# A change to a kernel

A Trainium2 kernel in Tile. Each change is traced through the code before it is run; then its result is given, and at the end why.

## The inputs

From the reference program:

~~~python
D_MODEL = 1024
BATCH = 1
SEQ = 512
DEPTH = 2
GRID_W = 64
CTX_LEN = 256
HEAD_DIM = 64
N_HEADS_A = 8
N_KV_A = 2
N_HEADS_B = 8
N_KV_B = 2
BRANCH_WIDTH = 512
CONV_K = 3
WINDOW = 128
Q_BLOCK = 128
N_BRANCH = 3
N_EXPERTS = 16
EXPERT_HIDDEN = 1024
CAPACITY_FACTOR = 2
ROPE_BASE = 10000.0
EPS = 1e-6
NEG_INF = -1e30
KV_A = N_KV_A * HEAD_DIM
KV_B = N_KV_B * HEAD_DIM
KV_END = 2 * KV_A + 2 * KV_B
OFF_QA = KV_END
OFF_QB = OFF_QA + N_HEADS_A * HEAD_DIM
OFF_CONV = OFF_QB + N_HEADS_B * HEAD_DIM
OFF_GATE = OFF_CONV + 3 * BRANCH_WIDTH
PROJ_WIDTH = OFF_GATE + N_BRANCH * D_MODEL
DEPTH_2 = 1
A_HEAD_DIM = 64
A_HEADS_PER_GROUP = 4
A_GROUPS = ((128, 1), (512, 4), (2048, 16))
A_HEADS = A_HEADS_PER_GROUP * len(A_GROUPS)
A_WIDTH = A_HEADS * A_HEAD_DIM
A_OUT = A_HEADS_PER_GROUP * A_HEAD_DIM
A_ROT_DIM = A_HEAD_DIM // 4
A_ROPE_THETA = 500000.0
B_HEADS = 8
B_NOPE = 64
B_ROPE = 32
B_QK = B_NOPE + B_ROPE
B_V = 64
B_Q_RANK = 512
B_KV_RANK = 256
B_ROPE_THETA = 10000.0
def setup_inputs(seed=0):
    out = dict(first_inputs(seed))
    for name, value in second_inputs(seed + 1).items():
        if name != "x":
            out[name + "_2"] = value
    return out
def setup_inputs(seed=0):
    import zlib
    import numpy as np
    out = dict(_drawn_inputs(seed))
    spreads = {}
    factors = {'g_mix': 3.532,
     'g_ffn': 4.627,
     'qg_a': 8.0,
     'kg_a': 8.0,
     'qg_b': 8.0,
     'kg_b': 8.0,
     'sink_b': 8.0,
     'b_gate_2': 64.0,
     'mla_q_norm_2': 22.68,
     'norm_mix_pre_2': 6.072,
     'mla_kv_norm_2': 8.0,
     'w_o_a_2': 3.127,
     'norm_mix_post_2': 8.0,
     'norm_mlp_pre_2': 8.0,
     'norm_mlp_post_2': 21.702}
    for name, (base, spread) in spreads.items():
        noise = np.random.default_rng([zlib.crc32(name.encode()), seed]).standard_normal(out[name].shape)
        drawn = base * np.exp(spread * noise) if base else spread * noise
        out[name] = __import__('jax').numpy.asarray(drawn.astype(out[name].dtype))
    for name, factor in factors.items():
        out[name] = (out[name] * factor).astype(out[name].dtype)
    return out
~~~

## The kernel

This version passes the check below. Parts that the changes do not touch are left out, as marked.

~~~python
from contextlib import ExitStack
import numpy as np
import concourse.bass as bass
import concourse.tile as tile
from concourse import mybir
F32 = mybir.dt.float32
F32R = mybir.dt.float32r
BF16 = mybir.dt.bfloat16
U32 = mybir.dt.uint32
AF = mybir.ActivationFunctionType
ALU = mybir.AluOpType
AX = mybir.AxisListType.X
PSUM = bass.MemoryType.PSUM
DRAM = bass.MemoryType.DRAM
D = 1024
KD = 8
TL = 512
TC = 256
NE = 16
EPS = 1e-6
MASKED = -(2.0 ** 100)
def shape_constants():
# ... lines 23 to 51 left out
    lat = (r // 64) == (e % 2)
# ... lines 53 to 56 left out
class Kernel:
    def __init__(self, tc, ins, out, dbg=None, stop=None):
        self.tc, self.nc, self.A, self.out = tc, tc.nc, ins, out
        self.dbg = dbg or {}
        self.background, self.later = [], []
        self.ticks, self.period, self.r, self.rp = 0, 1, {}, None
        self.route, self.aff = {}, {}
        self.dbufs = None
        self.stop = stop
    def dump(self, name, ap):
        if name in self.dbg:
            if ap.dtype == F32R:
                ap = ap.bitcast(F32)
            self.nc.sync.dma_start(self.dbg[name], ap)
    def mm3(self, ps, wh, wl, xh, xl, first, last):
        mm = self.nc.tensor.matmul
        mm(ps, wh, xh, start=first, stop=False)
        mm(ps, wh, xl, start=False, stop=False)
        mm(ps, wl, xh, start=False, stop=last)
    def weights(self, parts, n=1024):
# ... lines 77 to 79 left out
        raw = wp.tile([128, 1024], F32, name="raw", tag="raw", bufs=nraw)
        for dst, src in parts:
            nc.sync.dma_start(dst(raw), src)
        h = wp.tile([128, 1024], F32R, name="wh", tag="wh", bufs=nw)
# ... lines 84 to 97 left out
    def fm(self, W, nk, c0, ncol, xh, xl, T, consume, heads=False):
        for g in range(0, ncol, 256):
            gw = min(256, ncol - g)
            nj = gw // 128
            ps = [self.pd.tile([128, 512], F32, name="d", tag="d", bufs=self.dbufs) for _ in range(nj)]
            for ch in range(0, nk, 4):
                ck = min(4, nk - ch)
                if heads:
                    h, l = self.load_w_heads(W, c0 + g, gw)
                else:
                    h, l = self.load_w(W, ch, ck, c0 + g, gw)
                for jj in range(nj):
                    js = slice(jj * 128, jj * 128 + 128)
                    for k in range(ck):
                        self.mm3(ps[jj][:, :T], h[:, k, js], l[:, k, js], xh[:, ch + k, :], xl[:, ch + k, :],
                                 ch + k == 0, ch + k == nk - 1)
                    if ch + ck == nk:
                        consume(g // 128 + jj, ps[jj][:, :T])
                yield
    def accumulators(self, n):
        ps = [self.pd.tile([128, 512], F32, name="d", tag="d", bufs=self.dbufs) for _ in range(min(n, self.nd))]
        return ps + [self.po.tile([128, 512], F32, name="o", tag="o") for _ in range(n - len(ps))]
    def tm(self, W, nk, c0, ncol, xh, xl, T, consume, load=None):
        nt = T // 128
        per = 1024 // ncol
        load = load or self.load_w
        chunks = [(ch, min(per, nk - ch)) for ch in range(0, nk, per)]
        def product(t, ps, ch, ck, h, l):
            ts = slice(t * 128, t * 128 + 128)
            for k in range(ck):
                self.mm3(ps[:, :ncol], xh[:, ch + k, ts], xl[:, ch + k, ts], h[:, k, :], l[:, k, :],
                         ch + k == 0, ch + k == nk - 1)
        if len(chunks) <= 2:
            ws = [load(W, ch, ck, c0, ncol) for ch, ck in chunks]
            for t in range(nt):
                ps = self.pd.tile([128, 512], F32, name="d", tag="d", bufs=self.dbufs)
                for (ch, ck), (h, l) in zip(chunks, ws):
                    product(t, ps, ch, ck, h, l)
                self.flush(3)
                self.later.append([3, consume(t, ps[:, :ncol])])
                if t % 2:
                    yield
            return
        ps = self.accumulators(nt)
        for ch, ck in chunks:
            h, l = load(W, ch, ck, c0, ncol)
            for t in range(nt):
                product(t, ps[t], ch, ck, h, l)
            if ch + ck < nk:
                yield
        self.flush()
        for t in range(nt):
            self.later.append([2, consume(t, ps[t][:, :ncol])])
        yield
    def flush(self, keep=0):
# ... lines 153 to 164 left out
    def do(self, *gens):
        for g in gens:
            for _ in g:
                self.tick()
    def weave(self, dense, att, ratio):
        def step(gen, other):
            try:
                c = next(gen)
            except StopIteration:
                return False
            if gen is dense:
                self.tick()
            while c is not None and not c():
                assert step(other, gen)
            return True
        due, live = 0.0, True
        while step(dense, att):
            due += ratio
            while live and due >= 1:
                due -= 1
                live = step(att, dense)
        while step(att, dense):
            pass
    def rstd(self, r, s, n):
        nc = self.nc
        m = s.shape[1]
        nc.vector.tensor_scalar(r, s, 1.0 / n, EPS, ALU.mult, ALU.add)
        nc.gpsimd.tensor_tensor(r, r, self.mhalf[:, :m], ALU.pow)
    def spread(self, r, T):
        nc = self.nc
        ps = self.pd.tile([128, 512], F32, name="rps", tag="d", bufs=self.dbufs)
        for t in range(T // 128):
            dg = self.sp.tile([128, 128], F32, name="diag", tag="diag", bufs=2)
            nc.vector.tensor_scalar(dg, self.ident, r[:, t:t + 1], None, ALU.mult)
            nc.tensor.matmul(ps[:, t * 128:t * 128 + 128], self.ones, dg, start=True, stop=True)
        rb = (self.rp or self.tp).tile([128, T], F32, name="nr", tag="rstd" if self.rp is None else f"rstd{T}", bufs=1)
        nc.scalar.activation(rb, ps[:, :T], AF.Copy)
        return rb
    def norm(self, x, nk, T, n):
        nc = self.nc
        acc = None
        for k in range(nk):
            sq = self.tp.tile([128, T], F32, name="nsq", tag="tmp", bufs=5)
            nc.scalar.activation(sq, x[:, k, :], AF.Square)
            if acc is None:
                acc = sq
            else:
                nc.vector.tensor_add(acc, acc, sq)
        nt = T // 128
        ps = self.pd.tile([128, 512], F32, name="nps", tag="d", bufs=self.dbufs)
        for t in range(nt):
            nc.tensor.matmul(ps[:, t:t + 1], acc[:, t * 128:t * 128 + 128], self.ones[:, 0:1], start=True, stop=True)
        r = self.sp.tile([128, 4], F32, name="nrc", tag="nrc", bufs=2)
        self.rstd(r[:, :nt], ps[:, :nt], n)
        return self.spread(r, T)
    def split(self, h, l, x):
        self.nc.scalar.activation(h, x, AF.Copy)
        self.nc.vector.tensor_sub(l, x, h)
    def norm_split(self, x, nk, T, A, B, h, l, r=None):
        nc = self.nc
        if r is None:
            r = self.norm(x, nk, T, nk * 128)
        for k in range(nk):
            t = self.tp.tile([128, T], F32, name="xn", tag="tmp", bufs=5)
            nc.vector.scalar_tensor_tensor(t, x[:, k, :], A[:, k:k + 1], r, ALU.mult, ALU.mult)
            if B is None:
                self.split(h[:, k, :], l[:, k, :], t)
            else:
                nc.scalar.activation(h[:, k, :], t, AF.Identity, bias=B[:, k:k + 1])
                nc.vector.scalar_tensor_tensor(l[:, k, :], t, B[:, k:k + 1], h[:, k, :].bitcast(F32), ALU.add,
                                               ALU.subtract)
    def gained(self, x, A, h, l):
        nc = self.nc
        for k in range(x.shape[1]):
            nc.scalar.activation(h[:, k, :], x[:, k, :], AF.Copy, scale=A[:, k:k + 1])
            nc.vector.scalar_tensor_tensor(l[:, k, :], x[:, k, :], A[:, k:k + 1], h[:, k, :].bitcast(F32), ALU.mult,
                                           ALU.subtract)
    def column_rstd(self, x, r):
        nc = self.nc
        T = x.shape[2]
        acc = None
        for k in range(x.shape[1]):
            sq = self.tp.tile([128, T], F32, name="nsq", tag="tmp", bufs=5)
            nc.scalar.activation(sq, x[:, k, :], AF.Square)
            if acc is None:
                acc = sq
            else:
                nc.vector.tensor_add(acc, acc, sq)
        ps = self.pd.tile([128, 512], F32, name="nps", tag="d", bufs=self.dbufs)
# ... lines 254 to 259 stand in the diff
            self.nc.tensor.matmul(ps[:, i:i + 1], a, self.ones[:, 0:1], start=True, stop=True)
    def rows_to_cols(self, rows, n, name):
        nc = self.nc
        ps = self.pd.tile([128, 512], F32, name="cps", tag="d", bufs=self.dbufs)
        nc.tensor.transpose(ps[:, :n], rows[:n, :], self.ident[:n, :n])
        c = self.cp.tile([128, n], F32, name=name, tag=name)
        nc.vector.tensor_copy(c, ps[:, :n])
        return c
    def constants(self):
        nc, A, cp = self.nc, self.A, self.cp
        self.ident = cp.tile([128, 128], F32, name="ident")
        nc.sync.dma_start(self.ident, A["k_ident"])
        self.identr = cp.tile([128, 128], F32R, name="identr")
        nc.vector.tensor_copy(self.identr, self.ident)
        self.identb = cp.tile([128, 128], BF16, name="identb")
        nc.vector.tensor_copy(self.identb, self.ident)
        self.ones = cp.tile([128, 128], F32, name="ones")
        nc.vector.memset(self.ones, 1.0)
        self.mhalf = cp.tile([128, 8], F32, name="mhalf")
        nc.vector.memset(self.mhalf, -0.5)
        self.mask = self.load_masks(cp, 0, 2)
    def load_masks(self, pool, lo, hi):
        nc = self.nc
        m = pool.tile([128, hi - lo, 128], BF16, name="mask")
        for i in range(lo, hi):
            f = self.sp.tile([128, 128], F32, name="mf", tag="diag", bufs=2)
            nc.gpsimd.dma_start(f, self.A["k_mask"][:, i, :])
            nc.vector.tensor_copy(m[:, i - lo, :], f)
        return m
    def load_layer_vectors(self, l):
        nc, A = self.nc, self.A
        rows = self.tp.tile([128, 512], F32, name="rows", tag="hn", bufs=4)[:, :128]
        def ld(r0, ap, n):
            nc.scalar.dma_start(rows[r0:r0 + n, :], ap)
        v = lambda ap: ap.rearrange("(r p) -> r p", p=128)
        ld(0, v(A["b_ada"][l]), 48)
        ld(48, v(A["g_mix"][l]), 8)
        ld(56, v(A["g_ffn"][l]), 8)
        ld(64, A["conv_w"][l].rearrange("j (r p) -> (j r) p", p=128), 12)
        n = 76
        if l == 0:
            ld(76, v(A["c"][0]), 8)
            ld(84, v(A["c_ctx"]), 8)
            n = 92
        return self.rows_to_cols(rows, n, f"vec{l}")
    def silu_cond(self, vec):
        nc = self.nc
        cs = self.cp.tile([128, 8, 2], F32, name="cs")
        for i in range(2):
            nc.scalar.activation(cs[:, :, i], vec[:, 76 + 8 * i:84 + 8 * i], AF.Silu)
        cst = self.cp.tile([128, 8, 4], F32R, name="cst")
        nc.scalar.activation(cst[:, :, 0:2], cs, AF.Copy)
# ... lines 312 to 323 left out
    def drain(self):
        while self.background:
            self.step()
    def ada(self, l, pieces):
        nc = self.nc
        W = self.A["w_ada"][l]
        vec, mod = self.vec[l], self.mod[l]
        for p in pieces:
            s = self.tp.tile([128, 32], F32, name="asum", tag="asum", bufs=2)
            for q in range(4):
                ps = self.pd.tile([128, 512], F32, name="d", tag="d", bufs=self.dbufs)[:4, :256]
                for ch in range(0, 8, 4):
                    h, lo = self.load_w(W, ch, 4, p * 1024 + q * 256, 256)
# ... lines 337 to 360 left out
    def load_transposed(self, src, T, dst):
# ... lines 362 to 365 left out
        for t in range(nt):
            xts.append(self.xt.tile([128, 1024], F32, name="xtok"))
# ... lines 368 to 404 left out
    def head_norm(self, xv, H, gain, t):
        nc, tp = self.nc, self.tp
        W = H * 64
        view = lambda a: a[:, :W].rearrange("p (h d) -> p h d", d=64)
        sq = view(tp.tile([128, 512], F32, name="hsq", tag="hn", bufs=4))
# ... lines 410 to 413 left out
        n = view(tp.tile([128, 512], F32, name="hn", tag="hn", bufs=4))
# ... lines 415 to 425 left out
    def kv_consume(self, gain, kT, V):
        nc = self.nc
        def consume(t, ps):
            raw = self.tp.tile([128, 512], F32, name="kvraw", tag="hn", bufs=4)[:, :256]
# ... lines 430 to 452 left out
    def q_consume(self, gain, qT):
        nc = self.nc
        def consume(t, ps):
            raw = self.tp.tile([128, 512], F32, name="qraw", tag="hn", bufs=4)[:, :256]
# ... lines 457 to 476 left out
        p = self.pp.tile([128, s1 - s0], F32, name="prob", tag="prob", bufs=4)
# ... lines 478 to 486 left out
        pt = self.pt.tile([128, 512], F32, name="ppt", tag="t")
# ... lines 488 to 504 left out
    def attend(self, i, g, qT, kT, V, ckT, cV, lat, sink, oh, ol):
        nc = self.nc
        window = sink is not None
        tiles = [] if not lat else ([t for t in (i - 1, i, i + 1) if 0 <= t < 4] if window else list(range(4)))
        nl = len(tiles) * 128
        s0 = 512 - nl
        qs = slice(i * 128, i * 128 + 128)
        probs = []
        for h in range(4):
            S = self.ps.tile([128, 1024], F32, name="S", tag="S")
# ... lines 515 to 535 left out
    def conv(self, l, xh, xl, T, oh, ol):
        nc = self.nc
        W = self.A["w_in"][l]
        off = 1536
        cw = self.vec[l][:, 64:76]
        for hf in range(2):
            keep = {}
# ... lines 543 to 563 left out
    def branch(self, l, b, xh, xl, T, o, md, g0=0, g1=1024):
# ... lines 565 to 599 left out
    def mixer(self, l, lat, xh, xl, x_dram, md, gd, kvc, sink, xpool, h2d, row0, xL=None):
# ... lines 601 to 604 left out
        W = self.A["w_in"][l]
        kv = {}
# ... lines 607 to 612 left out
            kT = [self.ap.tile([128, 2, T], F32R, name="kT", tag="kT", bufs=3) for _ in range(2)]
            V = [self.ap.tile([128, nt, 128], F32R, name="V", tag="V", bufs=3) for _ in range(2)]
# ... lines 615 to 633 left out
        done = set()
# ... lines 635 to 662 left out
        mh = self.hx.tile([128, 8, T], F32R, name="mh", tag="xh")
        ml = self.hx.tile([128, 8, T], F32R, name="ml", tag="xl")
        self.do(self.last_branch(l, 1, T, ob, gd, md, mh, ml))
        xn = xpool.tile([128, 8, T], F32, name="xn", tag="x")
        if lat:
            self.drain()
# ... lines 669 to 672 left out
            xo = self.tp.tile([128, T], F32, name="xo", tag="tmp", bufs=5)
# ... lines 674 to 679 left out
    def ffn_input(self, l, lat, T, x, h2d, row0):
# ... lines 681 to 683 left out
        A, B = self.mcol(l, i, 4), self.mcol(l, i, 3)
# ... lines 685 to 691 left out
        for hf in range(2):
# ... lines 693 to 701 left out
        acc = self.tp.tile([128, 512], F32, name="acc", tag="oj", bufs=1)[:, :T]
        lg = self.po.tile([128, 512], F32, name="o", tag="o")[:, :nt * NE].rearrange("p (t e) -> p t e", e=NE)
        def put(j):
            sq = acc if j == 0 else self.tp.tile([128, 512], F32, name="sq", tag="tmp", bufs=5)[:, :T]
# ... lines 706 to 713 left out
            ps = self.ps.tile([128, 1024], F32, name="S", tag="S")
# ... lines 715 to 731 left out
                    ps = self.pt.tile([128, 512], F32, name="hpt", tag="t")
# ... lines 733 to 735 left out
                    tok = self.tp.tile([128, 512], F32, name="tok", tag="big", bufs=4)
# ... lines 737 to 748 left out
        pt = self.pd.tile([128, 512], F32, name="apt", tag="d", bufs=self.dbufs)
# ... lines 750 to 768 left out
        pt = self.pd.tile([128, 512], F32, name="rpt", tag="d", bufs=self.dbufs)
# ... lines 770 to 776 left out
        nc, cp = self.nc, self.cp
        rm = cp.tile([128, 2, NE], F32, name="rm", tag="rm")
        nc.sync.dma_start(rm, self.A["k_rows"])
        t = cp.tile([128, 2, NE], F32, name="slot", tag="slot")
# ... lines 781 to 794 left out
    def experts(self, l, xL, xCd, h2d):
        nc, A = self.nc, self.A
        both = l == 0
        with ExitStack() as es:
            P = lambda n, b, **k: self.pool(es, n, b, **k)
# ... lines 800 to 850 left out
                        yl[nm, hl] = yp.tile([128, 1024], F32R, name=nm + "hl"[hl], tag=nm[:2] + "hl"[hl], bufs=bufs)
# ... lines 852 to 916 left out
            self.drain()
            if both:
                nc.sync.dma_start(xCd, xC)
    def pool(self, es, n, b=1, **k):
        if k.get("space") is not DRAM:
            k["reuse_waits"] = "tile"
        return es.enter_context(self.tc.tile_pool(name=n, bufs=b, **k))
# ... lines 924 to 926 left out
        self.tp, self.sp = self.pool(es, "tmp", 2), self.pool(es, "small", 4)
        self.pd, self.ps = self.pool(es, "pd", d, space=PSUM), self.pool(es, "ps", 1, space=PSUM)
        self.pt, self.po = self.pool(es, "pt", t, space=PSUM), self.pool(es, "po", 1, space=PSUM)
    def attention_pools(self, es, **k):
        self.ap, self.pp, self.hp = self.pool(es, "at", **k), self.pool(es, "pp", 2, **k), self.pool(es, "hp", 2, **k)
    def first_block(self):
        nc, A = self.nc, self.A
        dp = self.dp
# ... lines 935 to 942 left out
        self.vec, self.mod = {}, {}
# ... lines 944 to 946 left out
        for l in range(2):
            first = l == 0
            with ExitStack() as es:
# ... lines 950 to 952 left out
                with ExitStack() as e1:
# ... lines 954 to 970 left out
                    lh = self.hx.tile([128, 8, TL], F32R, name="hh", tag="xh")
                    ll = self.hx.tile([128, 8, TL], F32R, name="hl", tag="xl")
                    with ExitStack() as e2:
                        if first:
# ... lines 975 to 985 left out
                            hx = self.pool(e2, "hx0")
                            hh, hl = (hx.tile([128, 8, TC], F32R, name="hC" + c) for c in "hl")
                        else:
                            xc0 = self.op.tile([128, 8, TC], F32, name="xC", tag="o")
                            nc.sync.dma_start(xc0, xCd)
                            hh, hl = (self.ap.tile([128, 8, TC], F32R, name="hC" + c, tag="qT", bufs=2) for c in "hl")
# ... lines 992 to 1012 left out
                if first:
                    with ExitStack() as e1:
# ... lines 1015 to 1018 left out
                        hh = self.hx.tile([128, 8, TC], F32R, name="hh", tag="xh")
                        hl = self.hx.tile([128, 8, TC], F32R, name="hl", tag="xl")
# ... lines 1021 to 1025 left out
                        self.drain()
# ... lines 1027 to 1057 left out
    def turn_heads(self, src, dst, n):
        nc = self.nc
        for lo in range(0, n, 4):
            hi = min(n, lo + 4)
            w = src(lo).shape[1]
            pt = self.pt.tile([128, 512], F32, name="tpt", tag="t")
            for i in range(lo, hi):
                c = (i - lo) * 128
                nc.tensor.transpose(pt.bitcast(F32R)[:w, c:c + 128], src(i), self.identr)
            p = pt[:w, :(hi - lo) * 128].rearrange("p (i f) -> p i f", f=128)
            if lo == 0:
                nc.scalar.activation(dst(lo, hi), p, AF.Copy)
            else:
                nc.vector.tensor_copy(dst(lo, hi), p)
    def dilated_heads(self, jp, hh, hl, pool, r, r8, parts):
        nc = self.nc
        W = self.A["w_in_2"]
        if "k" in parts:
            self.heads2 = (pool.tile([128, 6, TL], F32R, name="qT2", tag="qT2"),
                           pool.tile([128, 6, 2, TL], F32R, name="kT2", tag="kT2"),
                           pool.tile([128, 4, 3, 4, 64], F32R, name="V2", tag="V2"))
        qT, kT, V = self.heads2
        def rotated(t, ps, scale):
            raw = self.tp.tile([128, 512], F32, name="draw", tag="hn", bufs=4)[:, :384]
# ... lines 1082 to 1092 left out
        def k(t, ps):
            v = rotated(t, ps, r)
            for c in range(0, 6, 2):
# ... lines 1096 to 1100 left out
                dst = kT[:, c:c + 2, :, t * 128:t * 128 + 128].rearrange("p h x f -> p (h x) f")
                self.turn_heads(lambda i: hl_[:, i].rearrange("p a d -> p (a d)"), lambda lo, hi: dst, 4)
        def val(t, ps):
            raw = self.tp.tile([128, 512], F32, name="vraw", tag="hn", bufs=4)[:, :384]
# ... lines 1105 to 1108 left out
        for nm in parts:
# ... lines 1110 to 1112 left out
            if nm == "v":
                ps.append(self.pt.tile([128, 512], F32, name="vps", tag="t"))
            else:
                ps.append(self.ps.tile([128, 1024], F32, name="S", tag="S"))
# ... lines 1117 to 1128 left out
        pt = self.pt.tile([128, 512], F32, name="ppt", tag="t")
# ... lines 1130 to 1140 left out
    def join_head(self, o, par, oh, ol, turned=False):
        nc = self.nc
        m, c = slice(64 * par, 64 * par + 64), slice(64 - 64 * par, 128 - 64 * par)
        f = self.tp.tile([128, 512], F32, name="oj", tag="oj", bufs=1)
        nc.scalar.activation(f[m], o[c], AF.Copy)
        nc.vector.tensor_add(f[m], f[m], o[m])
        f, oh, ol = f[m], oh[m], ol[m]
        if turned:
            f = f.rearrange("p (c j) -> p c j", c=4)
            oh, ol = (a.rearrange("p (j c) -> p c j", c=4) for a in (oh, ol))
        nc.scalar.activation(oh, f, AF.Copy)
        nc.vector.tensor_sub(ol, f, oh)
    def dilated_attend(self, par, qT, kT, V, oh, ol, ready):
        nc = self.nc
        probs = []
        for c in range(4):
            cs = slice(c * 128, c * 128 + 128)
            S = self.ps.tile([128, 1024], F32, name="S", tag="S")
# ... lines 1159 to 1164 left out
            probs.append(self.softmax_head(S, 0, 768, None))
            yield
        yield ready
        o = self.po.tile([128, 512], F32, name="o", tag="o")
        for n in range(6):
            g, k0 = (0, n * 128) if n < 4 else (n - 3, 512 + (n - 4) * 128)
            blocks = [p[:, k0:k0 + 128] for p in probs]
            vs = [V[:, n if g == 0 else c, g, par * 2:par * 2 + 2].rearrange("p a d -> p (a d)") for c in range(4)]
# ... lines 1173 to 1175 left out
        self.join_head(o, par, oh, ol, True)
        yield
    def gate2(self, a, hh, hl, rb, gd):
        nc = self.nc
        def put(j, ps):
            g = self.tp.tile([128, TL], F32, name="g2", tag="tmp", bufs=5)
            nc.vector.tensor_mul(g, ps, rb)
            nc.scalar.activation(g, g, AF.Tanh, scale=0.5, bias=self.hb[:, a * 8 + j:a * 8 + j + 1])
            nc.sync.dma_start(gd[a][:, j, :], g)
        return self.fm(self.A["w_in_2"], 8, 3104 + a * 1024, 1024, hh, hl, TL, put)
    def mla_latents(self, hh, hl, r, vec, kpe, rq, rk, ld):
        nc, W = self.nc, self.A["w_in_2"]
        for c0, n, off, rr in ((2304, 4, 24, rq), (2816, 2, 28, rk)):
            acc = self.tp.tile([128, TL], F32, name="lacc", tag="lacc", bufs=1)
            def put(j, ps):
                sq = self.tp.tile([128, TL], F32, name="lsq", tag="tmp", bufs=5) if j else acc
                nc.scalar.activation(sq, ps, AF.Square)
                if j:
                    nc.vector.tensor_add(acc, acc, sq)
                h, l = (self.tp.tile([128, TL], F32R, name="lt", tag="tmp", bufs=5) for _ in range(2))
                g = vec[:, off + j:off + j + 1]
                nc.scalar.activation(h, ps, AF.Copy, scale=g)
                nc.vector.scalar_tensor_tensor(l, ps, g, h.bitcast(F32), ALU.mult, ALU.subtract)
                nc.sync.dma_start(ld[0][:, off - 24 + j, :], h.bitcast(F32))
                nc.sync.dma_start(ld[1][:, off - 24 + j, :], l.bitcast(F32))
            yield from self.fm(W, 8, c0, n * 128, hh, hl, TL, put)
            ps = self.pd.tile([128, 512], F32, name="lps", tag="d", bufs=self.dbufs)
            for t in range(4):
                nc.tensor.matmul(ps[:, t:t + 1], acc[:, t * 128:t * 128 + 128], self.ones[:, 0:1], start=True, stop=True)
            nc.vector.tensor_mul(rr, ps[:, :4], r)
            nc.vector.tensor_mul(rr, rr, r)
            self.rstd(rr, rr, n * 128)
            nc.vector.tensor_mul(rr, rr, r)
            yield
        ps = self.pd.tile([128, 512], F32, name="d", tag="d", bufs=self.dbufs)
        h, l = self.load_w(W, 0, 8, 3072, 32)
        for k in range(8):
            self.mm3(ps[:32, :], h[:, k], l[:, k], hh[:, k, :], hl[:, k, :], k == 0, k == 7)
        kr = self.tp.tile([128, 512], F32, name="kr", tag="tmp", bufs=5)
        nc.scalar.activation(kr[:32], ps[:32, :], AF.Copy)
        pt = self.pd.tile([128, 512], F32, name="kpt", tag="d", bufs=self.dbufs)
        for t in range(4):
            nc.tensor.transpose(pt[:, t * 32:t * 32 + 32], kr[:32, t * 128:t * 128 + 128], self.ident[:32, :32])
        nc.vector.tensor_mul(kpe, pt[:, :128].rearrange("p (t d) -> p t d", d=32), r[:, :, None].to_broadcast([128, 4, 32]))
# ... lines 1220 to 1231 stand in the diff
            nc.vector.tensor_sub(x[:, 1], v, x[:, 0])
            for i in range(2):
                self.turn_heads(lambda h: x[:, i, h], lambda lo, hi: dst[:, i, :, t * 128:t * 128 + 128], 4)
        def q(t, ps):
            raw = self.tp.tile([128, 512], F32, name="mraw", tag="hn", bufs=4)[:, :384]
            nc.scalar.activation(raw, ps, AF.Copy, scale=rq[:, t:t + 1])
            v = raw.rearrange("p (h d) -> p h d", d=96)
            self.small_rotary(v[:, :, 64:96], self.rope_m, t, 16)
            place(v, qT, t)
        def kv(t, ps):
            raw = self.tp.tile([128, 512], F32, name="mraw", tag="hn", bufs=4)
            nc.scalar.activation(raw, ps, AF.Copy, scale=rk[:, t:t + 1])
            r = raw.rearrange("p (h d) -> p h d", d=128)
            kf = self.tp.tile([128, 512], F32, name="mkf", tag="hn", bufs=4)[:, :384]
            kf = kf.rearrange("p (h d) -> p h d", d=96)
            nc.gpsimd.tensor_copy(kf[:, :, :64], r[:, :, :64])
            nc.gpsimd.tensor_copy(kf[:, :, 64:], kpe[:, t, None, :].to_broadcast([128, 4, 32]))
            place(kf, kT, t)
            v = r[:, :, 64:].rearrange("p (g a) d -> p g a d", a=2)
            nc.scalar.activation(V[:, t, :, 0::3], v, AF.Copy)
# ... lines 1252 to 1257 stand in the diff
        probs = []
        for i in range(4):
            S = self.ps.tile([128, 512], F32, name="S3", tag="S3", bufs=2)
            qs = slice(i * 128, i * 128 + 128)
            self.mm3(S, qT[:, 0, h, qs], qT[:, 1, h, qs], kT[:, 0, h], kT[:, 1, h], True, True)
            st = self.sp.tile([128, 4], F32, name="st", tag="st")
            nm, ls = st[:, 0:1], st[:, 1:2]
            nc.vector.tensor_reduce(nm, S, axis=AX, op=ALU.max, negate=True)
            nc.vector.tensor_scalar(nm, nm, scale, None, ALU.mult)
            p = self.pp.tile([128, 512], F32, name="prob3", tag="prob", bufs=6)
            nc.scalar.activation(p, S, AF.Exp, bias=nm, scale=scale, accum_out=ls)
            nc.vector.reciprocal(ls, ls)
            nc.vector.tensor_scalar(p, p, ls, None, ALU.mult)
            probs.append(p)
            yield
        o = self.po.tile([128, 512], F32, name="o", tag="o")
        for t in range(4):
            if t:
                yield
            self.pv_chunk([p[:, t * 128:t * 128 + 128] for p in probs], o,
                          [V[:, t, h // 2, h % 2 * 2:h % 2 * 2 + 2].rearrange("p a d -> p (a d)")], t == 0, t == 3)
        self.join_head(o, h % 2, oh, ol)
        yield
    def second_block(self, x):
        nc, A = self.nc, self.A
        gd = [self.dp.tile([128, 8, TL], F32, name=f"g2d{i}") for i in range(2)]
# ... lines 1284 to 1289 stand in the diff
            self.nd = 3
            self.pd, self.pt = self.pool(es, "pd", 3, space=PSUM), self.pool(es, "pt", 2, space=PSUM)
            self.po = self.pool(es, "po", 1, space=PSUM)
            rows = self.tp.tile([128, 512], F32, name="rows2", tag="tmp", bufs=5)[:, :128]
            n = 0
            for nm in ("norm_mix_pre_2", "b_gate_2", "mla_q_norm_2", "mla_kv_norm_2", "norm_mix_post_2",
                       "norm_mlp_pre_2", "norm_mlp_post_2"):
                r = A[nm].shape[0] // 128
                nc.scalar.dma_start(rows[n:n + r, :], A[nm].rearrange("(r p) -> r p", p=128))
                n += r
            vec = self.rows_to_cols(rows, n, "vec2")
            self.hb = self.cp.tile([128, 16], F32, name="hb")
            nc.vector.tensor_scalar(self.hb, vec[:, 8:24], 0.5, None, ALU.mult)
            with ExitStack() as e1:
                op = self.pool(e1, "o2")
                hx, kp = self.pool(e1, "hx"), self.pool(e1, "rope2")
# ... lines 1306 to 1310 left out
                kpe = kp.tile([128, 4, 32], F32, name="kpe")
                rr = kp.tile([128, 5, 4], F32, name="rr")
                rx, rt, r8, rq, rk = (rr[:, i] for i in range(5))
                hh = hx.tile([128, 8, TL], F32R, name="hh", tag="xh")
                hl = hx.tile([128, 8, TL], F32R, name="hl", tag="xl")
                self.gained(x, vec[:, 0:8], hh, hl)
                self.column_rstd(x, rr[:, 0:2])
                nc.vector.tensor_scalar(r8, rt, 0.125, None, ALU.mult)
                rb = self.spread(rx, TL)
                nc.sync.dma_start(xd, x)
                oA = op.tile([128, 2, 2, TL], F32R, name="oA")
                with ExitStack() as e2:
                    self.pp = self.pool(e2, "pp", 2)
                    ap = self.pool(e2, "at2")
                    self.ps = self.pool(e2, "ps", 1, space=PSUM)
                    done = set()
                    def attend(jp):
                        for par in range(2):
                            yield from self.dilated_attend(par, *self.heads2, oA[:, 0, jp], oA[:, 1, jp],
                                                           lambda: jp in done)
                    def beside(jp):
                        yield from self.dilated_heads(jp, hh, hl, ap, rt, r8, "v")
                        done.add(jp)
                        if jp == 0:
                            yield from self.mla_latents(hh, hl, rx, vec, kpe, rq, rk, ld)
# ... lines 1336 to 1342 stand in the diff
                    ap = self.pool(e2, "at3")
                    self.pp = self.pool(e2, "pp", 2)
# ... lines 1345 to 1365 stand in the diff
                def mix_b(j, ps):
                    t = self.tp.tile([128, TL], F32, name="gb", tag="tmp", bufs=5)
                    nc.sync.dma_start(t, gd[1][:, j, :])
                    old = self.tp.tile([128, TL], F32, name="ga", tag="tmp", bufs=5)
                    nc.sync.dma_start(old, ad[:, j, :])
                    nc.vector.scalar_tensor_tensor(t, t, 1.0, ps, ALU.add, ALU.mult)
                    nc.vector.tensor_add(t, t, old)
# ... lines 1373 to 1390 stand in the diff
                    def act(j, ps):
                        t = self.tp.tile([128, TL], F32, name="fr", tag="tmp", bufs=5)
                        nc.scalar.activation(t, ps, AF.Relu)
                        nc.vector.scalar_tensor_tensor(t, ps, 0.0, t, ALU.max, ALU.mult)
                        self.split(uh[:, j, :], ul[:, j, :], t)
                    def add(j, ps):
                        if g == 0:
# ... lines 1398 to 1428 stand in the diff
            self.dp = self.pool(es, "dram", space=DRAM)
            self.xlp = self.pool(es, "xl")
            if self.stop == "second":
                x = self.xlp.tile([128, 8, TL], F32, name="xL", tag="x")
                self.cp_init = ExitStack()
                with ExitStack() as e:
                    self.open_dense(e)
                    self.constants()
                    self.xt = self.pool(e, "xt", 6)
                    for _ in self.load_transposed(self.A["x"][0], TL, x):
                        pass
                self.second_block(x)
                return
            x = self.first_block()
            if self.stop is None:
                self.second_block(x)
NAMES = ["x", "c", "ctx", "c_ctx", "w_ada", "b_ada", "g_mix", "g_ffn", "w_in", "qg_a", "kg_a", "qg_b", "kg_b",
         "sink_b", "conv_w", "w_branch", "w_out", "w_router", "w_e_gate", "w_e_up", "w_e_down", "norm_mix_pre_2",
         "w_in_2", "b_gate_2", "mla_q_norm_2", "mla_w_uq_2", "mla_kv_norm_2", "mla_w_ukv_2", "w_o_a_2", "w_o_b_2",
         "w_out_2", "norm_mix_post_2", "norm_mlp_pre_2", "w_ff1_2", "w_ff2_2", "norm_mlp_post_2"]
def kernel(**inputs):
    import concourse.bacc as bacc
    from concourse.bass_utils import run_bass_kernel_spmd
# ... lines 1452 to 1458 left out
    out = nc.dram_tensor("out0", (1, TL, D), F32, kind="ExternalOutput").ap()
# ... lines 1460 to 1463 left out
~~~

## The check

Each version is built for the chip and then run in the instruction-level simulator with its race detector on. The run must end, and the outputs must be finite and agree with the reference within bounds. A version can fail by a data race, a semaphore race, a deadlock, NaN or inf, wrong values, a read of memory that it has not written, or a refusal by the build. The simulator fills memory that was never written with NaN and refuses most reads of bytes that still belong to an earlier tile. Tile gives a tile its slot at its first write; tiles of one tag take their slots in the order in which the code first writes them, while other ready work may be reordered; a deadlock over slots is found when the kernel is built.

## Change 1, to the kernel above

~~~diff
--- before.py
+++ after.py
@@ -254,6 +254,10 @@
         self.fold(ps, acc)
         n = r.shape[1] * r.shape[2]
         self.rstd(r.rearrange("p a t -> p (a t)"), ps[:, :n], x.shape[1] * 128)
+    def column(self, acc, r):
+        ps = self.pd.tile([128, 512], F32, name="nps", tag="d", bufs=self.dbufs)
+        self.fold(ps, acc)
+        self.rstd(r, ps[:, :4], D)
     def fold(self, ps, acc):
         for i in range(8):
             a = acc[:, i * 128:i * 128 + 128] if i < 4 else acc[:, i - 4::4]
@@ -1220,12 +1224,11 @@
         for t in range(4):
             self.small_rotary(kpe[:, t:t + 1, :], self.rope_m, t, 16)
         yield
-    def mla_heads(self, hg, qn, kn, kpe, rq, rk, pool, hx):
+    def mla_heads(self, hg, qn, kn, kpe, rq, rk, pool, hx, heads):
         nc, A = self.nc, self.A
         qT = hx.tile([128, 2, 4, TL], F32R, name="mq", tag="xh")[:96]
         kT = hx.tile([128, 2, 4, TL], F32R, name="mk", tag="xl")[:96]
         V = pool.tile([128, 4, 2, 4, 64], F32R, name="mv", tag="mv", bufs=2)
-        self.heads2 = qT, kT, V
         def place(v, dst, t):
             x = self.tp.tile([128, 2, 4, 96], F32R, name="mhl", tag="big", bufs=2)
             nc.scalar.activation(x[:, 0], v, AF.Copy)
@@ -1252,6 +1255,7 @@
             nc.vector.tensor_sub(V[:, t, :, 1:3], v, V[:, t, :, 0::3])
         yield from self.tm(A["mla_w_ukv_2"], 2, hg * 512, 512, *kn, TL, kv)
         yield from self.tm(A["mla_w_uq_2"], 4, hg * 384, 384, *qn, TL, q)
+        heads.append((qT, kT, V))
     def mla_attend(self, h, qT, kT, V, oh, ol):
         nc = self.nc
         scale = 96.0 ** -0.5
@@ -1284,6 +1288,7 @@
         ld = [self.dp.tile([128, 6, TL], F32, name=f"l2d{i}") for i in range(2)]
         ad = self.dp.tile([128, 8, TL], F32, name="a2d")
         xd = self.dp.tile([128, 8, TL], F32, name="x2d")
+        hd = self.dp.tile([TL, D], F32, name="h2t")
         with ExitStack() as es:
             self.wps = [(self.pool(es, "w", 3), 2, 3)]
             self.tp, self.sp = self.pool(es, "tmp", 2), self.pool(es, "small", 4)
@@ -1336,7 +1341,7 @@
                         yield from self.gate2(jp, hh, hl, rb, gd)
                     for jp in range(2):
                         self.do(self.dilated_heads(jp, hh, hl, ap, rt, r8, "kq"))
-                        self.weave(beside(jp), attend(jp), (20 / 24, 20 / 16)[jp])
+                        self.weave(beside(jp), attend(jp), (20 / 24, 20 / 13)[jp])
                     self.dump("oa2", oA)
                 oB = self.xlp.tile([128, 2, 4, TL], F32R, name="oB", tag="x")
                 with ExitStack() as e2:
@@ -1345,21 +1350,23 @@
                     self.ps = self.pool(e2, "ps", 1, space=PSUM)
                     lat = [ap.tile([128, 6, TL], F32R, name=f"lat{i}") for i in range(2)]
                     for i in range(2):
-                        nc.sync.dma_start(lat[i].bitcast(F32), ld[i])
+                        nc.gpsimd.dma_start(lat[i].bitcast(F32), ld[i])
                     qn, kn = ([t[:, c0:c1] for t in lat] for c0, c1 in ((0, 4), (4, 6)))
-                    def attend(hg):
-                        for h in range(4):
-                            c = hg * 2 + h // 2
-                            yield from self.mla_attend(h, *self.heads2, oB[:, 0, c], oB[:, 1, c])
+                    done, heads = set(), []
+                    def attend():
+                        for h in range(8):
+                            yield lambda: len(heads) > h // 4
+                            yield from self.mla_attend(h % 4, *heads[h // 4], oB[:, 0, h // 2], oB[:, 1, h // 2])
+                    def beside():
+                        yield from self.fm(A["w_o_a_2"], 2, 0, 1024, oA[:, 0], oA[:, 1], TL, mix_a)
+                        yield from self.mla_heads(1, qn, kn, kpe, rq, rk, ap, hx, heads)
                     def mix_a(j, ps):
                         t = self.tp.tile([128, TL], F32, name="ga", tag="tmp", bufs=5)
                         nc.sync.dma_start(t, gd[0][:, j, :])
                         nc.vector.scalar_tensor_tensor(t, t, 1.0, ps, ALU.add, ALU.mult)
                         nc.sync.dma_start(ad[:, j, :], t)
-                    self.do(self.mla_heads(0, qn, kn, kpe, rq, rk, ap, hx))
-                    self.weave(self.fm(A["w_o_a_2"], 2, 0, 1024, oA[:, 0], oA[:, 1], TL, mix_a), attend(0), 32 / 4)
-                    self.do(self.mla_heads(1, qn, kn, kpe, rq, rk, ap, hx))
-                    self.do(attend(1))
+                    self.do(self.mla_heads(0, qn, kn, kpe, rq, rk, ap, hx, heads))
+                    self.weave(beside(), attend(), 2)
                     self.dump("ob2", oB)
                 mh = hx.tile([128, 8, TL], F32R, name="mh", tag="xh")
                 ml = hx.tile([128, 8, TL], F32R, name="ml", tag="xl")
@@ -1373,18 +1380,54 @@
                     self.split(mh[:, j, :], ml[:, j, :], t)
                 self.do(self.fm(A["w_o_b_2"], 4, 0, 1024, oB[:, 0], oB[:, 1], TL, mix_b))
                 h = self.xlp.tile([128, 8, TL], F32, name="mix", tag="x")
-                self.do(self.fm(A["w_out_2"], 8, 0, 1024, mh, ml, TL,
-                                lambda j, ps: nc.scalar.activation(h[:, j, :], ps, AF.Copy, scale=0.5)))
-                self.dump("mix2", h)
-                self.post(h, vec[:, 30:38], xd)
-                self.dump("h2mid", h)
-            nc.sync.dma_start(xd, h)
+                acc = self.tp.tile([128, TL], F32, name="acc", tag="lacc", bufs=1)
+                hg = self.cp.tile([128, 8], F32, name="hg")
+                nc.vector.tensor_scalar(hg, vec[:, 30:38], 0.5, None, ALU.mult)
+                def mixed(j, ps):
+                    sq = self.tp.tile([128, TL], F32, name="sq", tag="tmp", bufs=5) if j else acc
+                    nc.scalar.activation(sq, ps, AF.Square, scale=0.5)
+                    if j:
+                        nc.vector.tensor_add(acc, acc, sq)
+                    nc.scalar.activation(h[:, j, :], ps, AF.Copy, scale=hg[:, j:j + 1])
+                self.do(self.fm(A["w_out_2"], 8, 0, 1024, mh, ml, TL, mixed))
+                rm = self.cp.tile([128, 4], F32, name="rm")
+                self.column(acc, rm)
+                rb = self.spread(rm, TL)
             with ExitStack() as e1:
                 hx, fp, gp = self.pool(e1, "hx"), self.pool(e1, "ff"), self.pool(e1, "hid", 2)
-                hh = hx.tile([128, 8, TL], F32R, name="hh")
-                hl = hx.tile([128, 8, TL], F32R, name="hl")
-                self.norm_split(h, 8, TL, vec[:, 38:46], None, hh, hl)
+                pu = self.pool(e1, "pu", 2, space=PSUM)
+                hh = hx.tile([128, 8, TL], F32R, name="hh", tag="xh")
+                hl = hx.tile([128, 8, TL], F32R, name="hl", tag="xl")
+                for k in range(8):
+                    xo = self.tp.tile([128, TL], F32, name="xo", tag="tmp", bufs=5)
+                    nc.sync.dma_start(xo, xd[:, k, :])
+                    nc.vector.tensor_mul(h[:, k, :], h[:, k, :], rb)
+                    nc.vector.tensor_add(h[:, k, :], h[:, k, :], xo)
+                    self.gained(h[:, k:k + 1], vec[:, 38 + k:39 + k], hh[:, k:k + 1], hl[:, k:k + 1])
+                self.dump("h2mid", h)
                 ff = fp.tile([128, 8, TL], F32, name="ff")
+                r2 = self.cp.tile([128, 2, 4], F32, name="r2")
+                self.column_rstd(h, r2)
+                r2 = r2[:, 0]
+                keep = []
+                def tokens():
+                    for t in range(4):
+                        for hf in range(2):
+                            pt = self.pt.tile([128, 512], F32, name="hpt", tag="t")
+                            for j in range(4):
+                                nc.tensor.transpose(pt[:, j * 128:j * 128 + 128], h[:, hf * 4 + j, t * 128:t * 128 + 128],
+                                                    self.ident)
+                            o = self.tp.tile([128, 512], F32, name="htok", tag="hn", bufs=4)
+                            nc.scalar.activation(o, pt, AF.Copy)
+                            nc.sync.dma_start(hd[t * 128:t * 128 + 128, hf * 512:hf * 512 + 512], o)
+                            yield
+                    keep.append(self.xlp.tile([128, 4, 1024], F32, name="htok", tag="x"))
+                    nc.sync.dma_start(keep[0], hd.rearrange("(t p) f -> p t f", p=128))
+                    yield
+                self.background, self.ticks, self.period = [tokens()], -4, 1
+                acc = self.tp.tile([128, TL], F32, name="acc", tag="lacc", bufs=1)
+                gff = vec[:, 46:54]
+                turned = []
                 for g in range(4):
                     uh = gp.tile([128, 8, TL], F32R, name="uh", tag="uh")
                     ul = gp.tile([128, 8, TL], F32R, name="ul", tag="ul")
@@ -1398,31 +1441,43 @@
                             nc.vector.tensor_copy(ff[:, j, :], ps)
                         else:
                             nc.vector.tensor_add(ff[:, j, :], ff[:, j, :], ps)
+                        if g < 3:
+                            return
+                        sq = self.tp.tile([128, TL], F32, name="sq", tag="tmp", bufs=5) if j else acc
+                        nc.scalar.activation(sq, ff[:, j, :], AF.Square)
+                        if j:
+                            nc.vector.tensor_add(acc, acc, sq)
+                        nc.scalar.activation(ff[:, j, :], ff[:, j, :], AF.Copy, scale=gff[:, j:j + 1])
+                        if j % 4 < 3:
+                            return
+                        turned[:] = [(self.pt, self.pt, pu, pu)[t].tile([128, 512], F32, name="fpt", tag="ttuu"[t], bufs=2)
+                                     for t in range(4)]
+                        for t in range(4):
+                            for i in range(4):
+                                nc.tensor.transpose(turned[t][:, i * 128:i * 128 + 128],
+                                                    ff[:, j - 3 + i, t * 128:t * 128 + 128], self.ident)
+                        if j == 3:
+                            for t in range(4):
+                                nc.scalar.activation(ff[:, t, :], turned[t], AF.Copy)
                     self.do(self.fm(A["w_ff1_2"], 8, g * 1024, 1024, hh, hl, TL, act))
+                    if g == 3:
+                        self.drain()
                     self.do(self.fm(A["w_ff2_2"][g * 1024:g * 1024 + 1024], 8, 0, 1024, uh, ul, TL, add))
-                self.dump("ff2", ff)
-                self.post(ff, vec[:, 46:54], xd)
-                for t in range(4):
-                    tok = self.tp.tile([128, 1024], F32, name="otok", tag="big", bufs=2)
-                    for hf in range(2):
-                        pt = self.pd.tile([128, 512], F32, name="d", tag="d", bufs=self.dbufs)
-                        for j in range(4):
-                            nc.tensor.transpose(pt[:, j * 128:j * 128 + 128], ff[:, hf * 4 + j, t * 128:t * 128 + 128],
-                                                self.ident)
-                        if hf == 0:
-                            nc.scalar.activation(tok[:, :512], pt, AF.Copy)
-                        else:
-                            nc.vector.tensor_copy(tok[:, 512:], pt)
-                    nc.sync.dma_start(self.out[0, t * 128:t * 128 + 128, :], tok)
-    def post(self, m, g, xd):
-        nc = self.nc
-        r = self.norm(m, 8, TL, D)
-        for k in range(8):
-            xo = self.tp.tile([128, TL], F32, name="xo", tag="tmp", bufs=5)
-            nc.sync.dma_start(xo, xd[:, k, :])
-            t = self.tp.tile([128, TL], F32, name="pn", tag="tmp", bufs=5)
-            nc.vector.tensor_mul(t, m[:, k, :], r)
-            nc.vector.scalar_tensor_tensor(m[:, k, :], t, g[:, k:k + 1], xo, ALU.mult, ALU.add)
+                ps = self.po.tile([128, 512], F32, name="o", tag="o")
+                self.fold(ps, acc)
+                q = self.cp.tile([128, 2, 4], F32, name="q")
+                nc.vector.tensor_mul(q[:, 0], r2, r2)
+                nc.vector.tensor_mul(q[:, 1], q[:, 0], q[:, 0])
+                nc.vector.tensor_mul(q[:, 1], q[:, 1], ps[:, :4])
+                self.rstd(q[:, 1], q[:, 1], D)
+                nc.vector.tensor_mul(q[:, 1], q[:, 1], q[:, 0])
+                htok = keep[0]
+                for hf in (1, 0):
+                    for t in range(4):
+                        o = htok[:, t, hf * 512:hf * 512 + 512]
+                        nc.vector.scalar_tensor_tensor(o, turned[t] if hf else ff[:, t, :], q[:, 1, t:t + 1], o,
+                                                       ALU.mult, ALU.add)
+                        nc.sync.dma_start(self.out[0, t * 128:t * 128 + 128, hf * 512:hf * 512 + 512], o)
     def run(self):
         with ExitStack() as es:
             self.cp = self.pool(es, "const")
~~~

### Trace

1. Hunks in order.
- `column`: new helper, one `pd` tile (tag "d"), `fold`, then `rstd` on `ps[:, :4]`.
- `mla_heads`: `self.heads2` is replaced by `heads.append` after both `tm` calls. `qT` and `kT` stay in `hx` under tags "xh" and "xl"; `V` has `bufs=2`.
- `hd`: new DRAM tile [512, 1024].
- First weave: ratio 20/13 for `jp` 1.
- The `lat` loads move from the sync queue to GpSimd.
- One `attend` over 8 heads is woven with `beside` (`fm` on `w_o_a_2`, then `mla_heads(1)`), ratio 2.
- `mixed`, `hg`, `rm`, `rb`: `post` is folded in. Tags "lacc", "tmp", "rstd".
- MLP block: PSUM pool `pu` (2), `r2`, `tokens` (tags "t", "hn", "x"), `turned` (tags "t", "u"), final `fold` into `po`, output from `htok`.

2. First weave. The ratio only moves interleaving points. `yield ready` still holds the PV part until `jp in done`, and `weave` runs `att` to its end afterwards. No operand changes.

3. `lat` loads. Both sides are F32 through `bitcast`, so no cast is needed, and a plain copy from the GpSimd queue is legal. `ld` is written by `mla_latents` earlier in code order, and Tile tracks that tile.

4. Second weave, the slots. `hx = self.pool(e1, "hx")` takes the default `b=1`, and `mq` and `mk` pass no `bufs`. Tags "xh" and "xl" therefore hold one slot each. Group 0's `qT0` and `kT0` occupy them until their last reader. The last reader of both is the `mm3(S, qT[:, 0, h, qs], ..., kT[:, 0, h], ...)` of head 3, `i = 3`. The old code ran `attend(0)` to its end inside `weave` before `mla_heads(1)`. That ordering in the code goes away with the removed lines. The question is whether `kT1` or `qT1` is now first written before that reader.

5. Counting attend steps. `weave` makes one dense step, then 2 attend steps. Per head there is 1 guard yield, 4 yields in the `i` loop, 3 in the `t` loop and 1 final yield, 9 in all. Head 0 takes steps 1 to 9, head 1 10 to 18, head 2 19 to 27. Head 3 has its guard at 28 and its score matmuls at 29 to 32. Step 32 follows dense step 16.

6. Counting dense steps. `fm` with `nk=2`, `ncol=1024` has 4 groups of one chunk each: steps 1 to 4. The kv `tm` has `per = 2`, one chunk, so the short branch applies, with yields at `t = 1, 3`: steps 5 and 6. `kv` contains no `yield`, so `consume(t, ps[:, :ncol])` runs at once, and `place(kf, kT, t)` writes `kT1` in step 5. Only 8 attend steps precede it; head 0 has not reached `join_head`. The q `tm` has `per = 1024 // 384 = 2` and two chunks, again the short branch: steps 7 and 8, with `qT1` first written in step 7. The dense generator ends on the ninth call, after 16 attend steps. Heads 2 and 3 of group 0 come entirely after all of `mla_heads(1)`. The guard `len(heads) > h // 4` protects only the Python list.

7. Does the scheduler escape by reordering? The copies into `kT1` need the "xl" slot, released only after head 3's step 32. Other ready work may pass them, so a cycle needs a tag shared between both streams. `turn_heads` takes `pt` tag "t", from a pool with 2 slots. `place` calls it twice per `t` (`i` = 0, 1; `n = 4` gives one tile each). In dense step 5, `t = 0` takes two "t" tiles, A and B. The transposes write them, and their only readers are the `activation(dst(lo, hi), p, AF.Copy)` into `kT1`. Both slots stay held until `kT1` gets its slot. The tiles for `t = 1` queue behind them.

8. The attend side. The body of `pv_chunk` is left out; the printed line ahead of the gap after 1128 allocates `ppt` with tag "t" in `self.pt`, just before `join_head`, in the helper that takes the probability blocks. Tiles of one tag are first written in code order. Head 0's four `pv_chunk` calls fall in steps 6 to 9; the one in step 9 follows dense step 5. It and every chunk of heads 1 to 3 need a "t" slot after A and B.

9. Can the score matmuls of heads 1 to 3 finish without PV? `prob3` has `bufs=6` and `S3` has `bufs=2`. Head 0's four `p` tiles are each read by every chunk, including the blocked `t = 3` chunk, so they stay live. Head 1 gets two more `p` slots (`i` = 0, 1). Its `i = 2` and `i = 3` score tiles fill both "S3" slots, and their `Exp` has no `p` slot to write. Head 2's first `mm3` then has no "S3" slot. Head 3's `mm3` never runs, so `kT0` is never released. The cycle: the `kT1` write waits on the `kT0` release, which waits on "S3", which waits on "prob", which waits on a "t" slot, which waits on the `kT1` write. Even if head 0 completed, head 1 would hold four and head 2 would stall the same way, still short of head 3. The cycle is fixed by slot counts and holds on every schedule.

10. `mixed` and `column`. `acc` is written at `j = 0` by the Square and summed afterwards. Squaring with `scale=0.5` matches the old `0.5 * ps`, and `hg` carries the gain with the half. `fold` writes columns 0 to 7, and `column` reads 0 to 3, the block layout that `spread` expects. `rb` is consumed in the `k` loop and no later `spread` follows.

11. MLP scaling. `gained` leaves out the row rstd `r2`. Squared ReLU makes the true output `r2²·ff`, its sum of squares `r2⁴·Σff²`, and the final factor rstd times `r2²`. The `q` lines compute exactly that.

12. `tokens`. `keep[0]` takes tag "x" (one slot) after `h`; the last readers of `h` are `column_rstd` and the transposes, both earlier in code. `hd` is written in all 8 pieces before the reload. `tick` and `step` are left out; `drain` at `g == 3` finishes the generator before `keep[0]` is used.

13. PSUM and `turned`. `pd` 3, `pt` 2, `po` 1 and `pu` 2 make 8 banks, with `ps` closed. At `j == 3` the transposes read `ff[:, 0:4]` before the copies overwrite it, which frees all four tiles for `j == 7`. Those four are read by the final loop at `hf = 1`, and the last `fold` uses `po`, so it needs none of their slots. The final `scalar_tensor_tensor` has one PSUM tensor input, as the Trainium skill's page PSUM — Partial Sum Buffer allows.

14. Weighing. Steps 10 to 13 close. Step 9 gives a slot cycle over "xl", "t", "prob" and "S3" that is certain, and a deadlock over slots is found at build, before any simulated access. The one unseen link is the exact body of `pv_chunk`. The forecast is a deadlock reported when the kernel is built.

Verdict before the run: it deadlocks (chance of passing: 4 in 100).

### Result

The version deadlocked.

~~~text
DeadlockException: Deadlock detected!
Tile mk_29404 (needed by I-29432, InstActivation from kernel.py::1073) is waiting for a slot of tag 'xl' of pool 'hx' (bufs=1); all of that tag's slots are held by mk_28929.
Tile tpt_29456 (needed by I-29457, InstMatmult from kernel.py::1070) is waiting for a slot of tag 't' of pool 'pt' (bufs=2); all of that tag's slots are held by tpt_29427, tpt_29433.
Tile ga_30437 (needed by I-30438, InstDMACopy from kernel.py::1377) is waiting for a slot of tag 'tmp' of pool 'tmp' (bufs=5); all of that tag's slots are held by ga_30389, ga_30409, gb_30387, gb_30407, gb_30435.
Tile mhl_29527 (needed by I-29528, InstActivation from kernel.py::1234) is waiting for a slot of tag 'big' of pool 'tmp' (bufs=2); all of that tag's slots are held by mhl_29453, mhl_29498.
Tile prob3_29659 (needed by I-29660, InstActivation from kernel.py::1272) is waiting for a slot of tag 'prob' of pool 'pp' (bufs=6); all of that tag's slots are held by prob3_29248, prob3_29287, prob3_29298, prob3_29337, prob3_29551, prob3_29562.
Tile S3_29798 (needed by I-29799, InstMatmult from kernel.py::73) is waiting for a slot of tag 'S3' (without tag= or offset=, a tile's tag is its name) of pool 'ps' (bufs=2); all of that tag's slots are held by S3_29652, S3_29663.
Tile mraw_29724 (needed by I-29725, InstActivation from kernel.py::1240) is waiting for a slot of tag 'hn' of pool 'tmp' (bufs=4); all of that tag's slots are held by mkf_29524, mraw_29591, mraw_29628, mraw_29687.
Tile raw_30595 (needed by I-30596, InstDMACopy from kernel.py::82) is waiting for a slot of tag 'raw' (without tag= or offset=, a tile's tag is its name) of pool 'w' (bufs=2); all of that tag's slots are held by raw_30513, raw_30565.
Tile wh_30515 (needed by I-30517, InstActivation from kernel.py::85) is waiting for a slot of tag 'wh' (without tag= or offset=, a tile's tag is its name) of pool 'w' (bufs=3); all of that tag's slots are held by wh_30371, wh_30419, wh_30467.
[cut]
~~~

## Trying a fix

Steps 4 to 9 found this fault: `mk_29404` needs the one "xl" slot that `mk_28929` holds, `tpt_29427` and `tpt_29433` fill "t", six `prob3` tiles fill "prob", and `S3_29652` and `S3_29663` fill "S3". The message is cut. The repair must emit group 0's last score matmuls before `mla_heads(1)`.

~~~diff
--- before.py
+++ after.py
@@ -1357,8 +1357,14 @@
                         for h in range(8):
                             yield lambda: len(heads) > h // 4
-                            yield from self.mla_attend(h % 4, *heads[h // 4], oB[:, 0, h // 2], oB[:, 1, h // 2])
+                            for n, c in enumerate(self.mla_attend(h % 4, *heads[h // 4], oB[:, 0, h // 2],
+                                                                  oB[:, 1, h // 2])):
+                                if h == 3 and n == 3:
+                                    done.add(0)
+                                yield c
                     def beside():
                         yield from self.fm(A["w_o_a_2"], 2, 0, 1024, oA[:, 0], oA[:, 1], TL, mix_a)
+                        yield lambda: 0 in done
                         yield from self.mla_heads(1, qn, kn, kpe, rq, rk, ap, hx, heads)
+                        yield
                     def mix_a(j, ps):
                         t = self.tp.tile([128, TL], F32, name="ga", tag="tmp", bufs=5)
~~~

The gate opens at attend step 32, so every reader of `qT0` and `kT0` precedes `mla_heads(1)` in code, and no slot is added. Head 4's guard now meets an unfinished dense generator; the last bare `yield` keeps its final call, which appends to `heads`, from ending it and tripping `assert step(other, gen)`. Head 3's remaining chunks hold no "t" tile across a yield, likely, since `pv_chunk` is left out. A fault in the MLP part could have been hidden. Chance of passing: 85 in 100.

The patched version passed the check.

The run confirms that the build now ends and the simulated outputs pass; the patched version was not run on a chip. The patch cures the fault without adding a slot. The "must" before the patch is too strict: a second slot for "xl" and "xh", if it fits, would also break the cycle. It gives up part of the planned interleaving: in code order, `mla_heads(1, ...)` now follows group 0's last score matmuls, so it is woven only with head 3's remaining steps. That head 3's chunks hold no "t" tile across a yield rested on the left-out `pv_chunk`.

## Why change 1 failed

The rule comes from the check's terms and the message: a tile gets its slot at its first write, tiles of one tag are first written in code order, and when all of a tag's slots are still held, the next tile of that tag waits.

The kernel before the change had the same tags and the same single slots for `qT` and `kT`. It was protected because `weave` ran `attend(0)` to its end before `self.do(self.mla_heads(1, ...))`.

On a chip. The build stops while the instructions are being ordered, so no program exists and nothing reaches a chip.

The trace in hindsight. Steps 7 and 9 decided it, with step 6 giving the early first write.

Step 5 has a false sentence: "Step 32 follows dense step 16". The dense generator yields only 8 times (4, 2 and 2), as step 6 then counts, so attend step 32 runs in the closing `while step(att, dense)` loop.

Step 8 rested on the left-out body of `pv_chunk`. Six held `prob3` tiles fit its reading, but the printed part of the message names no `ppt`.

The trace named no second fault, and the run showed none. The patched version leaves the code of steps 2, 3 and 10 to 13 as it was, and its pass agrees with those steps without testing any of them alone.

To carry over. When a change weaves the producer of the next group into the consumer loop of the current one, look up `bufs` for each tag the producer writes and count yields to see whether its first write is traced before the holder's last reader. If it is, follow the tags that both streams share for a cycle.
